# Compressed-attention stage: four-deep score ring, relocated probability buffers, and the wait for the probability stores carried into the attention stage

A Trainium2 kernel in raw Bass, reviewed for correctness before it was run.

## The reference

~~~python
import jax, jax.numpy as jnp
from jax import lax
import numpy as np
D_MODEL = 1024
BATCH = 1
SEQ = 1024
DEPTH = 2
N_MIXERS = 2
NSA_HEADS = 16
NSA_KV_GROUPS = 4
NSA_HEAD_DIM = D_MODEL // NSA_HEADS
NSA_HPG = NSA_HEADS // NSA_KV_GROUPS
NSA_KV_W = NSA_KV_GROUPS * NSA_HEAD_DIM
N_BRANCH = 3
CMP_LEN = 32
CMP_STRIDE = 16
CMP_HIDDEN = NSA_HEAD_DIM
SLC_LEN = 64
SLC_TOPN = 8
WINDOW = 512
Q_BLOCK = 128
FORCE_SCORE = 1.0e4
NEG_BIG = -1.0e30
NSA_SPLITS = [NSA_HEADS * NSA_HEAD_DIM + k * NSA_KV_W for k in range(0, 7)]
NSA_IN_W = NSA_HEADS * NSA_HEAD_DIM + 6 * NSA_KV_W + N_BRANCH * NSA_HEADS
SG_WIDTH = 2 * D_MODEL
SG_GROUPS = 16
SG_GROUP_W = SG_WIDTH // SG_GROUPS
SG_CHUNK = 128
FFN_HIDDEN = 2816
CONV_W = 3
EPS = 1e-6
N_NSA_LAYERS = (DEPTH + 1) // 2
N_SG_LAYERS = DEPTH // 2
kernel_name = "nsa_gmlp_interleaved_convffn_trunk"
def rmsnorm(x, g):
    xf = x.astype(jnp.float32)
    y = xf * lax.rsqrt(jnp.mean(xf * xf, axis=-1, keepdims=True) + EPS)
    return (y * g.astype(jnp.float32)).astype(x.dtype)
def layernorm(x, g, b):
    xf = x.astype(jnp.float32)
    mu = jnp.mean(xf, axis=-1, keepdims=True)
    var = jnp.mean(jnp.square(xf - mu), axis=-1, keepdims=True)
    y = (xf - mu) * lax.rsqrt(var + EPS)
    return (y * g.astype(jnp.float32) + b.astype(jnp.float32)).astype(x.dtype)
def masked_softmax(s, mask):
    s = jnp.where(mask, s.astype(jnp.float32), NEG_BIG)
    m = jnp.max(s, axis=-1, keepdims=True)
    e = jnp.where(mask, jnp.exp(s - m), 0.0)
    den = jnp.sum(e, axis=-1, keepdims=True)
    return e / jnp.maximum(den, 1e-30)
def compress_blocks(k, pe, w1, w2):
    T = k.shape[1]
    n_cmp = (T - CMP_LEN) // CMP_STRIDE + 1
    idx = np.arange(n_cmp)[:, None] * CMP_STRIDE + np.arange(CMP_LEN)[None, :]
    kb = k[:, idx] + pe[None, None, :, None, :]
    kb = jnp.transpose(kb, (0, 1, 3, 2, 4)).reshape(k.shape[0], n_cmp, NSA_KV_GROUPS, CMP_LEN * NSA_HEAD_DIM)
    h = jax.nn.gelu(jnp.einsum('bngf,fh->bngh', kb, w1))
    return jnp.einsum('bngh,hd->bngd', h, w2)
def cmp_to_slc_weights(n_cmp, n_slc):
    cs = np.arange(n_cmp)[:, None] * CMP_STRIDE
    ss = np.arange(n_slc)[None, :] * SLC_LEN
    ov = np.clip(np.minimum(cs + CMP_LEN, ss + SLC_LEN) - np.maximum(cs, ss), 0, None)
    return jnp.asarray(ov.astype(np.float32) / np.float32(CMP_LEN))
def nsa_mixer(x, w_in, cmp_pe, cmp_w1, cmp_w2, w_out):
    B, T, _ = x.shape
    G, HPG, DH = NSA_KV_GROUPS, NSA_HPG, NSA_HEAD_DIM
    scale = DH ** -0.5
    proj = x @ w_in
    q, kc, vc, ks, vs, kw, vw, gl = jnp.split(proj, NSA_SPLITS, axis=-1)
    q = q.reshape(B, T, G, HPG, DH)
    kc, vc, ks, vs, kw, vw = [a.reshape(B, T, G, DH) for a in (kc, vc, ks, vs, kw, vw)]
    gates = jax.nn.sigmoid(gl.astype(jnp.float32)).reshape(B, T, G, HPG, N_BRANCH)
    t = jnp.arange(T)
    kcmp = compress_blocks(kc, cmp_pe[0], cmp_w1[0], cmp_w2[0])
    vcmp = compress_blocks(vc, cmp_pe[1], cmp_w1[1], cmp_w2[1])
    n_cmp = kcmp.shape[1]
    cmp_end = jnp.arange(n_cmp) * CMP_STRIDE + CMP_LEN - 1
    cmp_mask = cmp_end[None, :] <= t[:, None]
    s_cmp = jnp.einsum('btghd,bngd->bghtn', q, kcmp) * scale
    p_cmp = masked_softmax(s_cmp, cmp_mask)
    o_cmp = jnp.einsum('bghtn,bngd->btghd', p_cmp.astype(vcmp.dtype), vcmp)
    n_slc = T // SLC_LEN
    imp = jnp.einsum('bghtn,nj->bgtj', p_cmp, cmp_to_slc_weights(n_cmp, n_slc))
    j = jnp.arange(n_slc)[None, :]
    blk = (t // SLC_LEN)[:, None]
    valid = j <= blk
    forced = (j == 0) | (j == blk) | (j == blk - 1)
    score = jnp.where(valid, imp + jnp.where(forced, FORCE_SCORE, 0.0), -FORCE_SCORE)
    n_sel = min(SLC_TOPN, n_slc)
    _, sel = lax.top_k(score, n_sel)
    ks_blocks = jnp.transpose(ks.reshape(B, n_slc, SLC_LEN, G, DH), (0, 3, 1, 2, 4))
    vs_blocks = jnp.transpose(vs.reshape(B, n_slc, SLC_LEN, G, DH), (0, 3, 1, 2, 4))
    kw_pad = jnp.pad(kw, ((0, 0), (WINDOW, 0), (0, 0), (0, 0)))
    vw_pad = jnp.pad(vw, ((0, 0), (WINDOW, 0), (0, 0), (0, 0)))
    gather = jax.vmap(jax.vmap(lambda blocks, ix: blocks[ix]))
    def block_fn(qb):
        s0 = qb * Q_BLOCK
        tq = s0 + jnp.arange(Q_BLOCK)
        qblk = lax.dynamic_slice_in_dim(q, s0, Q_BLOCK, axis=1)
        sel_b = lax.dynamic_slice_in_dim(sel, s0, Q_BLOCK, axis=2)
        kg = gather(ks_blocks, sel_b).reshape(B, G, Q_BLOCK, n_sel * SLC_LEN, DH)
        vg = gather(vs_blocks, sel_b).reshape(B, G, Q_BLOCK, n_sel * SLC_LEN, DH)
        kpos = (sel_b[..., None] * SLC_LEN + jnp.arange(SLC_LEN)).reshape(B, G, Q_BLOCK, n_sel * SLC_LEN)
        smask = (kpos <= tq[None, None, :, None])[:, :, None]
        s_s = jnp.einsum('bqghd,bgqkd->bghqk', qblk, kg) * scale
        p_s = masked_softmax(s_s, smask).astype(vg.dtype)
        o_s = jnp.einsum('bghqk,bgqkd->bqghd', p_s, vg)
        kwin = lax.dynamic_slice_in_dim(kw_pad, s0, WINDOW + Q_BLOCK, axis=1)
        vwin = lax.dynamic_slice_in_dim(vw_pad, s0, WINDOW + Q_BLOCK, axis=1)
        wpos = s0 - WINDOW + jnp.arange(WINDOW + Q_BLOCK)
        wmask = (wpos[None, :] <= tq[:, None]) & (wpos[None, :] > tq[:, None] - WINDOW) & (wpos[None, :] >= 0)
        s_w = jnp.einsum('bqghd,bkgd->bghqk', qblk, kwin) * scale
        p_w = masked_softmax(s_w, wmask).astype(vwin.dtype)
        o_w = jnp.einsum('bghqk,bkgd->bqghd', p_w, vwin)
        return o_s, o_w
    o_slc, o_win = lax.map(block_fn, jnp.arange(T // Q_BLOCK))
    o_slc = jnp.moveaxis(o_slc, 0, 1).reshape(B, T, G, HPG, DH)
    o_win = jnp.moveaxis(o_win, 0, 1).reshape(B, T, G, HPG, DH)
    o = (gates[..., 0:1] * o_cmp + gates[..., 1:2] * o_slc + gates[..., 2:3] * o_win).astype(x.dtype)
    return o.reshape(B, T, NSA_HEADS * DH) @ w_out
def sg_mixer(x, w_in, ln_g, ln_b, w_sp, b_sp, w_out):
    B, T, _ = x.shape
    z = jax.nn.gelu(x @ w_in)
    u, v = jnp.split(z, 2, axis=-1)
    v = layernorm(v, ln_g, ln_b)
    nc = T // SG_CHUNK
    v = v.reshape(B, nc, SG_CHUNK, SG_GROUPS, SG_GROUP_W)
    causal = jnp.tril(jnp.ones((SG_CHUNK, SG_CHUNK), dtype=bool))
    w = jnp.where(causal[None], w_sp, 0.0).astype(v.dtype)
    mixed = jnp.einsum('gts,bnsgf->bntgf', w, v) + b_sp.T[None, None, :, :, None]
    return (u * mixed.reshape(B, T, SG_WIDTH)) @ w_out
def conv_ffn(x, w_up, conv_w, conv_b, w_down):
    h = x @ w_up
    C = h.shape[-1]
    h = lax.conv_general_dilated(
        h, conv_w.reshape(CONV_W, 1, C).astype(h.dtype), window_strides=(1,),
        padding=[(CONV_W - 1, 0)], dimension_numbers=('NWC', 'WIO', 'NWC'),
        feature_group_count=C) + conv_b
    g, val = jnp.split(h, 2, axis=-1)
    return (jax.nn.silu(g) * val) @ w_down
def setup_inputs(seed: int = 0) -> dict:
    key = jax.random.key(seed)
    ks = jax.random.split(key, 18)
    nrm = jax.random.normal
    f32 = jnp.float32
    D, E, F, DH = D_MODEL, SG_WIDTH, FFN_HIDDEN, NSA_HEAD_DIM
    return {
        "x": nrm(ks[0], (BATCH, SEQ, D), f32),
        "norm_gains": 1.0 + 0.02 * nrm(ks[1], (DEPTH, 4, D), f32),
        "nsa_w_in": nrm(ks[2], (N_NSA_LAYERS, D, NSA_IN_W), f32) * D ** -0.5,
        "nsa_cmp_pe": 0.1 * nrm(ks[3], (N_NSA_LAYERS, 2, CMP_LEN, DH), f32),
        "nsa_cmp_w1": nrm(ks[4], (N_NSA_LAYERS, 2, CMP_LEN * DH, CMP_HIDDEN), f32) * (CMP_LEN * DH) ** -0.5,
        "nsa_cmp_w2": nrm(ks[5], (N_NSA_LAYERS, 2, CMP_HIDDEN, DH), f32) * CMP_HIDDEN ** -0.5,
        "nsa_w_out": nrm(ks[6], (N_NSA_LAYERS, NSA_HEADS * DH, D), f32) * (NSA_HEADS * DH) ** -0.5,
        "sg_w_in": nrm(ks[7], (N_SG_LAYERS, D, 2 * E), f32) * D ** -0.5,
        "sg_ln_g": 1.0 + 0.02 * nrm(ks[8], (N_SG_LAYERS, E), f32),
        "sg_ln_b": 0.02 * nrm(ks[9], (N_SG_LAYERS, E), f32),
        "sg_w_sp": nrm(ks[10], (N_SG_LAYERS, SG_GROUPS, SG_CHUNK, SG_CHUNK), f32) * SG_CHUNK ** -0.5,
        "sg_b_sp": 1.0 + 0.02 * nrm(ks[11], (N_SG_LAYERS, SG_GROUPS, SG_CHUNK), f32),
        "sg_w_out": nrm(ks[12], (N_SG_LAYERS, E, D), f32) * E ** -0.5,
        "ffn_w_up": nrm(ks[13], (DEPTH, D, 2 * F), f32) * D ** -0.5,
        "ffn_conv_w": nrm(ks[14], (DEPTH, CONV_W, 2 * F), f32) * CONV_W ** -0.5,
        "ffn_conv_b": 0.02 * nrm(ks[15], (DEPTH, 2 * F), f32),
        "ffn_w_down": nrm(ks[16], (DEPTH, F, D), f32) * F ** -0.5,
    }
def reference(x, norm_gains, nsa_w_in, nsa_cmp_pe, nsa_cmp_w1, nsa_cmp_w2, nsa_w_out,
              sg_w_in, sg_ln_g, sg_ln_b, sg_w_sp, sg_b_sp, sg_w_out,
              ffn_w_up, ffn_conv_w, ffn_conv_b, ffn_w_down):
    for i in range(DEPTH):
        g = norm_gains[i]
        slot = i // N_MIXERS
        h = rmsnorm(x, g[0])
        if i % N_MIXERS == 0:
            m = nsa_mixer(h, nsa_w_in[slot], nsa_cmp_pe[slot], nsa_cmp_w1[slot],
                          nsa_cmp_w2[slot], nsa_w_out[slot])
        else:
            m = sg_mixer(h, sg_w_in[slot], sg_ln_g[slot], sg_ln_b[slot],
                         sg_w_sp[slot], sg_b_sp[slot], sg_w_out[slot])
        x = x + rmsnorm(m, g[1])
        h = rmsnorm(x, g[2])
        x = x + rmsnorm(conv_ffn(h, ffn_w_up[i], ffn_conv_w[i], ffn_conv_b[i], ffn_w_down[i]), g[3])
    return x
_drawn_inputs = setup_inputs
def setup_inputs(seed=0):
    import zlib
    import numpy as np
    out = dict(_drawn_inputs(seed))
    spreads = {}
    factors = {}
    for name, (base, spread) in spreads.items():
        noise = np.random.default_rng([zlib.crc32(name.encode()), seed]).standard_normal(out[name].shape)
        drawn = base * np.exp(spread * noise) if base else spread * noise
        out[name] = __import__('jax').numpy.asarray(drawn.astype(out[name].dtype))
    for name, factor in factors.items():
        out[name] = (out[name] * factor).astype(out[name].dtype)
    return out
~~~

## The kernel before

This version passed the check below.

Parts that the change does not touch are left out, as marked.

~~~python
from contextlib import ExitStack
import concourse.bass as bass
from concourse import mybir
ALU = mybir.AluOpType
ACT = mybir.ActivationFunctionType
AX = mybir.AxisListType
F32 = mybir.dt.float32
F32R = mybir.dt.float32r
BF16 = mybir.dt.bfloat16
P = 128
D = 1024
T = 1024
NT = T // P
KD = D // P
HALF = 512
EPS = 1e-6
HEADS, GROUPS, DH = 16, 4, 64
HPG = HEADS // GROUPS
SCALE = DH ** -0.5
CMP_LEN, CMP_STRIDE = 32, 16
NCMP = (T - CMP_LEN) // CMP_STRIDE + 1
SLC_LEN, TOPN, WINDOW = 64, 8, 512
NSLC = T // SLC_LEN
FIRST_SEL = TOPN * SLC_LEN // P
FORCE, NEG = 1.0e4, -1.0e30
GATES = 3 * HEADS
KVW = GROUPS * DH
F = 2816
KF = F // P
E = 2 * D
KE = E // P
FM_TILES = (HEADS * DH + 4 * KVW) // P
BASE = 16640
CONST_AT, H_AT, Y_AT, WORK = 0, 4, 68, 100
class Chip:
    def __init__(self, nc, ctx):
        self.nc, self.tensors, self.in_stage = nc, {}, []
        self.banks = ctx.enter_context(nc.psum_tensor("banks", [P, 8, HALF], F32))
# ... lines 39 to 43 left out
        self.gates = self.at("gates", CONST_AT + 1.5, [P, NT, GATES])
        self.hT = [self.at(n, H_AT + 32 * j, [P, KD, T], F32R) for j, n in enumerate(("hT_hi", "hT_lo"))]
        self.y = self.at("y", Y_AT, [P, NT, D])
    def semaphore(self, name):
        self.in_stage.append(self.nc.alloc_semaphore(name=name))
        return self.in_stage[-1]
    def end_stage(self):
        self.nc.clear_and_free_semaphores(self.in_stage)
        self.nc.all_engine_barrier()
        self.in_stage = []
    def at(self, name, kb, shape, dt=F32):
        if name not in self.tensors:
            self.tensors[name] = self.nc.alloc_sbuf_tensor_at(name, shape, dt, offset=BASE + int(kb * 1024))
        return self.tensors[name]
def pair(ap):
# ... lines 59 to 72 left out
class Norm:
    PER_LOAD = 2
    def __init__(self, nc, chip, tag, x_in, x_out=None, post_gain=None, pre_gain=None, y_done=None,
                 x_at=WORK, rest_at=WORK + 32, lag=4, coming=(), coming_after=None):
        sem = lambda n: chip.semaphore(f"{tag}_{n}")
# ... lines 78 to 196 left out
def first_norm_stage(nc, chip, ctx, norm, w_fm):
    coming = [(raw[:], w_fm[c].rearrange("p (k c) -> p k c", k=KD)) for c, raw in enumerate(projection_raw(chip))]
    norm = Norm(nc, chip, coming=coming, **norm)
    filled, cut = (chip.semaphore(f"const_{n}") for n in ("filled", "cut"))
# ... lines 201 to 242 left out
def ffn_stage(nc, chip, ctx, tag, w_up, w_down, conv, norm):
    sem = lambda n: chip.semaphore(f"{tag}_{n}")
    ROUNDS = KF // 2
# ... lines 246 to 453 left out
def gmlp_v_stage(nc, chip, ctx, w_v, v_out, w_u, w_sp):
    sem = lambda n: chip.semaphore(f"v_{n}")
    CHUNKS, PIECES, KP = E // HALF, 4, 2
# ... lines 457 to 582 left out
def gmlp_stage(nc, chip, ctx, w_u, w_down, v_in, ln_g, ln_b, b_sp, norm):
    sem = lambda n: chip.semaphore(f"sg_{n}")
    ROUNDS = KE // 2
# ... lines 586 to 732 left out
                add_down(i, t)
        combine(1, KE - 1)
        dve.wait_ge(y_free, (ROUNDS - 1) * NT + 2)
        norm.vector(dve, before=lambda t: add_down(ROUNDS - 1, t))
    @block.tensor
    def _(pe):
        def gate(c, n):
            pe.wait_ge(up_w_ready, n + 1)
            pe.wait_ge(gelu_done, n)
            feature_major_product(nc, chip, 0, up_hi[c], up_lo[c]).then_inc(u_done, 1)
        def mix(c, n):
            pe.wait_ge(v_loaded[c], (n - c) * 8 + 16)
            pe.wait_ge(mix_biased, n)
            for s in range(NT):
                last = nc.tensor.matmul(banks[:, 2 + s // 4, (s % 4) * P:(s % 4 + 1) * P], vg[c][:, s, :],
                                        w_spT[:, bass.ds(n, 1), :].rearrange("s a t -> s (a t)"), start=True, stop=True)
            last.then_inc(mix_done, 1)
        def up(c, n):
            gate(c, n)
            mix(c, n)
        pe.sem_inc(u_done, 1)
        mix(0, 0)
        pe.wait_ge(rows_loaded, 32)
        pe.wait_ge(sums_kept, 1)
        for g in range(KE):
            last = nc.tensor.matmul(banks[:, 4 + g // 4, (g % 4) * P:(g % 4 + 1) * P], left[:, g * P:(g + 1) * P],
                                    right[:, g * P:(g + 1) * P], start=True, stop=True)
        last.then_inc(spread, 1)
        with pe.Fori(0, ROUNDS - 1) as i:
            up(1, i * 2 + 1)
            up(0, i * 2 + 2)
            down_product(nc, chip, pe, i, p_hi, p_lo, down_hi, down_lo, prod_split, down_w_ready, y_free, down_done)
        up(1, KE - 1)
        down_product(nc, chip, pe, ROUNDS - 1, p_hi, p_lo, down_hi, down_lo, prod_split, down_w_ready, y_free, down_done,
                     a_first=2)
        norm.tensor(pe)
FT_AT, KT_AT, V_AT, SEL_AT, ONEHOT_AT, VC_AT = 68, 116, 148, 164, 166, 174
SLC, WIN = 0, 1
class NsaState:
    def __init__(self, chip):
        self.qT = chip.at("qT", FT_AT, [P, HEADS // 2, T])
        self.cmp_in = chip.at("cmp_in", FT_AT + 32, [P, 2, GROUPS, T // 2])
        self.kT = chip.at("kT", KT_AT, [P, 2, GROUPS, T])
        self.v = chip.at("v_tok", V_AT, [P, NT, 2 * KVW])
        self.selT = chip.at("selT", SEL_AT, [GROUPS * NSLC, T], BF16)
        self.onehot = chip.at("onehot", ONEHOT_AT, [GROUPS * NSLC, GROUPS, T], BF16)
        self.vc = chip.at("vc_split", VC_AT, [NCMP, GROUPS, P], F32R)
def projection_raw(chip):
    return [chip.at(f"proj_raw_{c}", 164 + 4 * j, [P, KD, P]) for j, c in enumerate("ab")]
def nsa_projection_stage(nc, chip, ctx, nsa, w_fm, w_tok):
    sem = lambda n: chip.semaphore(f"proj_{n}")
    loaded, value_loaded = ([sem(f"{n}_{c}") for c in "ab"] for n in ("loaded", "value_loaded"))
    w_hi_done, w_ready, product_done, kept = sem("w_hi_done"), sem("w_ready"), sem("product_done"), sem("kept")
    value_w_hi, value_w_ready = sem("value_w_hi"), sem("value_w_ready")
    raw = projection_raw(chip)
    w_hi = [chip.at(f"proj_hi_{c}", 172 + 8 * j, [P, KD, P], F32R) for j, c in enumerate("ab")]
    w_lo = [chip.at(f"proj_lo_{c}", 176 + 8 * j, [P, KD, P], F32R) for j, c in enumerate("ab")]
    ROUNDS, Q_ROUNDS = FM_TILES // 2, HEADS // 4
    WIDTHS = [KVW, KVW + GATES]
    RAW_AT, HI_AT = (188, 164), (196, 176)
    value_raw = [chip.at(f"proj_value_raw{p}", RAW_AT[p], [P, KD, WIDTHS[p]]) for p in range(2)]
    value_lo = [chip.at(f"proj_value_lo{p}", RAW_AT[p], [P, KD, WIDTHS[p]], F32R) for p in range(2)]
    value_hi = [chip.at(f"proj_value_hi{p}", HI_AT[p], [P, KD, WIDTHS[p]], F32R) for p in range(2)]
    hT_hi, hT_lo = chip.hT
    bank_of = lambda t: (t + 4) % 8
    block = ctx.enter_context(nc.Block())
    @block.sync
    def _(sp):
        def load(c, n):
            sp.dma_start(raw[c][:], w_fm[n].rearrange("p (k c) -> p k c", k=KD)).then_inc(loaded[c], 16)
        def load_values(p):
            sp.dma_start(value_raw[p][:], w_tok[:, KD * KVW * p:KD * (KVW * p + WIDTHS[p])].rearrange(
                "p (k n) -> p k n", k=KD)).then_inc(value_loaded[p], 16)
        load_values(0)
        with sp.Fori(0, ROUNDS - 1) as i:
            for c in range(2):
                sp.wait_ge(w_ready, i * 2 + (c + 1))
                load(c, i * 2 + (c + 2))
        sp.wait_ge(w_ready, FM_TILES)
        sp.wait_ge(product_done, FM_TILES - 1)
        load_values(1)
    @block.scalar
    def _(act):
        def split(c, i, wait=None):
            if wait is not None:
                act.wait_ge(loaded[c], i * 16)
                act.wait_ge(product_done, wait)
            nc.scalar.activation(w_hi[c][:], raw[c][:], ACT.Copy).then_inc(w_hi_done, 1)
        def split_values(p):
            act.wait_ge(value_loaded[p], 16)
            nc.scalar.activation(value_hi[p][:], value_raw[p][:], ACT.Copy).then_inc(value_w_hi, 1)
        def keep(c, i):
            act.wait_ge(product_done, i * 2 + (c + 1))
            nc.scalar.activation(nsa.qT[:, bass.ds(i * 2 + c, 1), :].rearrange("p a t -> p (a t)"),
                                 pair(chip.banks[:, 2 * c:2 * c + 2, :]), ACT.Copy).then_inc(kept, 1)
        def keep_to_compress(c, i):
            act.wait_ge(product_done, i * 2 + (c + 1))
            for g in range(2):
                for parity in range(2):
                    last = nc.scalar.activation(nsa.cmp_in[64 * parity:64 * parity + 64, i - Q_ROUNDS, 2 * c + g, :],
                                                pair(chip.banks[64 * g:64 * g + 64, 2 * c:2 * c + 2, :])[:, parity::2], ACT.Copy)
            last.then_inc(kept, 1)
        def keep_keys(c, i):
            act.wait_ge(product_done, i * 2 + (c + 1))
            for g in range(2):
                for rows in range(2):
                    last = nc.scalar.activation(nsa.kT[64 * rows:64 * rows + 64, i - Q_ROUNDS - 2, 2 * c + g, :],
                                                pair(chip.banks[64 * g:64 * g + 64, 2 * c:2 * c + 2, :]), ACT.Copy)
            last.then_inc(kept, 1)
        def keep_values(p, t):
            act.wait_ge(product_done, FM_TILES + NT * p + t + 1)
            source = chip.banks[:, bank_of(t), 0:WIDTHS[p]]
            last = nc.scalar.activation(nsa.v[:, t, KVW * p:KVW * (p + 1)], source[:, 0:KVW], ACT.Copy)
            if p == 1:
                last = nc.scalar.activation(chip.gates[:, t, :], source[:, KVW:], ACT.Sigmoid)
# ... lines 848 to 857 left out
        for i in range(Q_ROUNDS, ROUNDS):
            for c in range(2):
                if i < Q_ROUNDS + 2:
                    keep_to_compress(c, i)
                else:
                    keep_keys(c, i)
                if i < ROUNDS - 1:
                    split(c, i + 1, wait=i * 2 + c + 1)
        split_values(1)
        for p in range(2):
            for t in range(NT):
                keep_values(p, t)
    @block.gpsimd
    def _(pool):
        with pool.Fori(0, ROUNDS) as i:
            for c in range(2):
                pool.wait_ge(w_hi_done, i * 2 + (c + 1))
                nc.gpsimd.tensor_tensor(w_lo[c][:], raw[c][:], w_hi[c][:].bitcast(F32), ALU.subtract).then_inc(w_ready, 1)
        for p in range(2):
            pool.wait_ge(value_w_hi, p + 1)
            nc.gpsimd.tensor_tensor(value_lo[p][:], value_raw[p][:], value_hi[p][:].bitcast(F32),
                                    ALU.subtract).then_inc(value_w_ready, 1)
    @block.tensor
    def _(pe):
        with pe.Fori(0, ROUNDS) as i:
            for c in range(2):
                pe.wait_ge(w_ready, i * 2 + (c + 1))
                pe.wait_ge(kept, i * 2 + (c + 1))
                feature_major_product(nc, chip, 2 * c, w_hi[c], w_lo[c]).then_inc(product_done, 1)
        for p in range(2):
            pe.wait_ge(value_w_ready, p + 1)
            for t in range(NT):
                if p or t >= 4:
                    pe.wait_ge(kept, 2 + FM_TILES + (t + 1 if p else 0))
                for k in range(KD):
                    for j, (h, w) in enumerate(((hT_hi, value_hi), (hT_hi, value_lo), (hT_lo, value_hi))):
                        last = nc.tensor.matmul(chip.banks[:, bank_of(t), 0:WIDTHS[p]], h[:, k, t * P:(t + 1) * P],
                                                w[p][:, k, :], start=(k == 0 and j == 0), stop=(k == KD - 1 and j == 2))
                last.then_inc(product_done, 1)
def nsa_compressed_stage(nc, chip, ctx, nsa, cmp_pe, cmp_w1, cmp_w2, p_cmp_out):
    sem = lambda n: chip.semaphore(f"cmp_{n}")
    k_loaded, v_loaded, mask_filled, mask_made = (sem(n) for n in ("k_loaded", "v_loaded", "mask_filled", "mask_made"))
    hidden_done, pe_kept, hidden, compressed, kc_ready, vc_hi, vc_ready = (
        sem(n) for n in ("hidden_done", "pe_kept", "hidden", "compressed", "kc_ready", "vc_hi", "vc_ready"))
    scored, biased, topped, expd, masked, inverted, normed, gated = (
        sem(n) for n in ("scored", "biased", "topped", "expd", "masked", "inverted", "normed", "gated"))
    stored = [sem(f"stored{b}") for b in range(2)]
    importance_zeroed, importance_done, step, chosen, sel_turned, sel_kept = (
        sem(n) for n in ("importance_zeroed", "importance_done", "step", "chosen", "sel_turned", "sel_kept"))
    PAIRS, RING, BATCH = CMP_LEN // 2, 3, 2
    BATCHES = (NT - FIRST_SEL) // BATCH
    ORDER = [(FIRST_SEL + s) % NT for s in range(NT)]
    w1 = chip.at("cmp_w1", H_AT, [P, 2, PAIRS, DH])
    w2 = chip.at("cmp_w2", H_AT + 8, [DH, 2, DH])
    pe_in = chip.at("cmp_pe", H_AT + 8.5, [P, 2, PAIRS])
    pe_out = chip.at("cmp_pe_out", H_AT + 8.75, [DH, 2])
    hid = [chip.at(f"cmp_hid_{c}", H_AT + 9 + j, [DH, GROUPS, NCMP]) for j, c in enumerate("kv")]
    kc = chip.at("cmp_k", H_AT + 11, [P, GROUPS, NCMP])
    open_bias = chip.at("cmp_open_bias", H_AT + 12, [P, NT, 64])
    open_mask = chip.at("cmp_open_mask", H_AT + 14, [P, 1, 64])
    valid = chip.at("sel_valid", H_AT + 14.5, [P, NT, NSLC])
    invalid_score = chip.at("sel_invalid", H_AT + 15, [P, NT, NSLC])
    forced = chip.at("sel_forced", H_AT + 15.5, [P, NT, NSLC])
    e = [chip.at(f"cmp_e{b}", H_AT + 16 + 4 * b, [P, HEADS, 64]) for b in range(RING)]
    pg = [chip.at(f"cmp_pg{b}", H_AT + 28 + 4 * b, [P, HEADS, 64]) for b in range(2)]
    negmax, den, inv = (chip.at(f"cmp_{n}", H_AT + 36 + j / 4, [P, RING, HEADS]) for j, n in enumerate(("negmax", "den", "inv")))
    imp = chip.at("cmp_imp", H_AT + 37, [P, NT - FIRST_SEL, GROUPS, 64])
    score, sel = (chip.at(f"cmp_{n}", H_AT + 45 + j, [P, BATCH, GROUPS, NSLC]) for j, n in enumerate(("score", "sel")))
    best = chip.at("cmp_best", H_AT + 47, [P, BATCH, GROUPS, 8])
    banks = chip.banks
    block = ctx.enter_context(nc.Block())
    @block.sync
    def _(sp):
        sp.dma_start(w1[:, 0], cmp_w1[0]).then_inc(k_loaded, 16)
        sp.dma_start(pe_in[:], cmp_pe).then_inc(k_loaded, 16)
        sp.dma_start(w2[:], cmp_w2).then_inc(k_loaded, 16)
        sp.dma_start(w1[:, 1], cmp_w1[1]).then_inc(v_loaded, 16)
        for s, t in enumerate(ORDER):
            sp.wait_ge(gated, s + 1)
            sp.dma_start(p_cmp_out[t * P:(t + 1) * P, :, 0:NCMP], pg[s % 2][:, :, 0:NCMP]).then_inc(stored[s % 2], 16)
        for b in range(2):
            sp.wait_ge(stored[b], 16 * (NT // 2))
    @block.gpsimd
    def _(pool):
        fills = [(open_bias, 0.0), (open_mask, 1.0), (valid, 1.0), (invalid_score, 0.0), (forced, FORCE), (nsa.onehot, 0.0)]
        for m, value in fills:
            nc.gpsimd.memset(m[:], value).then_inc(mask_filled, 1)
        pool.wait_ge(mask_filled, len(fills))
        ended = dict(base=1 - CMP_LEN, pattern=[[P, NT], [-CMP_STRIDE, 64]], channel_multiplier=1)
        begun = dict(base=0, pattern=[[P, NT], [-SLC_LEN, NSLC]], channel_multiplier=1)
        near = dict(base=2 * SLC_LEN - 1, pattern=[[-P, NT], [SLC_LEN, NSLC]], channel_multiplier=-1)
        for m, fill, where in ((open_bias, NEG, ended), (open_mask, 0.0, dict(ended, pattern=[[-CMP_STRIDE, 64]])), (valid, 0.0, begun),
                               (invalid_score, -FORCE, begun), (forced, 0.0, near)):
            nc.gpsimd.affine_select(out=m[:], in_=m[:], compare_op=ALU.is_ge, fill=fill, **where).then_inc(mask_made, 1)
        nc.gpsimd.affine_select(
            out=nsa.onehot[:].rearrange("r g (j k) -> r g j k", k=SLC_LEN),
            in_=nsa.onehot[:].rearrange("r g (j k) -> r g j k", k=SLC_LEN), compare_op=ALU.not_equal, fill=1.0,
            base=0, pattern=[[-NSLC, GROUPS], [-1, NSLC], [0, SLC_LEN]], channel_multiplier=1).then_inc(mask_made, 1)
        pool.wait_ge(mask_made, 6)
        nc.gpsimd.memset(forced[:, :, 0:1], FORCE).then_inc(mask_made, 1)
        for s, t in enumerate(ORDER):
            view = e[s % RING][:, :, 0:NCMP]
            if t == 0:
                pool.wait_ge(expd, s + 1)
                nc.gpsimd.tensor_tensor(view, view, open_mask[:, :, 0:NCMP].broadcast_to([P, HEADS, NCMP]),
                                        ALU.mult).then_inc(masked, 1)
            pool.wait_ge(inverted, s + 1)
            nc.gpsimd.tensor_tensor(view, view, inv[:, s % RING, :].unsqueeze(2).broadcast_to([P, HEADS, NCMP]),
                                    ALU.mult).then_inc(normed, 1)
            pool.wait_ge(normed, s + 1)
            if s >= 2:
                pool.wait_ge(stored[s % 2], 16 * (s // 2))
            gate = chip.gates[:, t, :].rearrange("p (h c) -> p h c", c=3)[:, :, 0:1]
            nc.gpsimd.tensor_tensor(pg[s % 2][:, :, 0:NCMP], view, gate.broadcast_to([P, HEADS, NCMP]),
                                    ALU.mult).then_inc(gated, 1)
    @block.tensor
    def _(pe):
        for j in range(2):
            if j == 0:
                pe.wait_ge(k_loaded, 48)
            else:
                pe.wait_ge(v_loaded, 16)
            for l in range(PAIRS):
                last_pair = l + CMP_STRIDE // 2 * (NCMP - 1) + 1
                nc.tensor.matmul(banks[0:DH, 2 * j, 0:GROUPS * NCMP].rearrange("p (g n) -> p g n", g=GROUPS), w1[:, j, l, :],
                                 nsa.cmp_in[:, j, :, l:last_pair:CMP_STRIDE // 2], start=(l == 0), stop=(l == PAIRS - 1))
                last = nc.tensor.matmul(banks[0:DH, 2 * j + 1, 0:1], w1[:, j, l, :], pe_in[:, j, l:l + 1],
                                        start=(l == 0), stop=(l == PAIRS - 1))
            last.then_inc(hidden_done, 1)
        pe.wait_ge(hidden, 1)
# ... lines 988 to 994 left out
        def scores(s):
            b, t = s % 2, ORDER[s]
            if s >= 2:
                pe.wait_ge(biased, s - 1)
            for j in range(HEADS // 2):
                for a in range(2):
                    rows = slice(64 * a, 64 * a + 64)
                    last = nc.tensor.matmul(banks[:, 2 * b + a, 64 * j:64 * j + NCMP],
                                            nsa.qT[rows, j, t * P:(t + 1) * P], kc[rows, j // 2, :], start=True, stop=True)
            last.then_inc(scored, 1)
        def turn_selection(batch):
            pe.wait_ge(chosen, batch + 1)
            for x in range(BATCH):
                if batch > 0:
                    pe.wait_ge(sel_kept, (batch - 1) * BATCH + x + 1)
                nc.tensor.transpose(banks[0:GROUPS * NSLC, 6 + x % 2, 0:P], sel[:, x].rearrange("p g j -> p (g j)"),
                                    chip.ident[:]).then_inc(sel_turned, 1)
# ... lines 1012 to 1016 left out
    def _(act):
# ... lines 1018 to 1024 left out
        value = banks[0:NCMP, 5, 0:KVW].rearrange("n (g d) -> n g d", d=DH)
        nc.scalar.activation(nsa.vc[:, :, 0:DH], value, ACT.Copy).then_inc(vc_hi, 1)
        def keep_selection(batch):
            for x in range(BATCH):
                t = FIRST_SEL + batch * BATCH + x
                act.wait_ge(sel_turned, batch * BATCH + x + 1)
                nc.scalar.activation(nsa.selT[:, t * P:(t + 1) * P], banks[0:GROUPS * NSLC, 6 + x % 2, 0:P],
                                     ACT.Copy).then_inc(sel_kept, 1)
        for s in range(NT):
            b = s % RING
            act.wait_ge(topped, s + 1)
            for h in range(HEADS):
                view = e[b][:, h, 0:NCMP]
                last = nc.scalar.activation(view, view, ACT.Exp, bias=negmax[:, b, h:h + 1], accum_out=den[:, b, h:h + 1])
# ... lines 1039 to 1042 left out
    def _(dve):
# ... lines 1044 to 1054 left out
        value = banks[0:NCMP, 5, 0:KVW].rearrange("n (g d) -> n g d", d=DH)
        nc.vector.tensor_tensor(nsa.vc[:, :, DH:P], value, nsa.vc[:, :, 0:DH].bitcast(F32), ALU.subtract).then_inc(vc_ready, 1)
        dve.wait_ge(mask_made, 7)
        dve.wait_ge(importance_zeroed, 1)
        def shift(s):
            b, t = s % RING, ORDER[s]
            dve.wait_ge(scored, s + 1)
            if s >= RING:
                dve.wait_ge(gated, s - RING + 1)
                if s - RING < NT - FIRST_SEL:
                    dve.wait_ge(importance_done, s - RING + 1)
            for a in range(2):
                last = nc.vector.scalar_tensor_tensor(
                    out=e[b][:, a:HEADS:2, 0:NCMP],
                    in0=banks[:, 2 * (s % 2) + a, :].rearrange("p (j n) -> p j n", n=64)[:, :, 0:NCMP],
                    scalar=SCALE, in1=open_bias[:, t:t + 1, 0:NCMP].broadcast_to([P, HEADS // 2, NCMP]),
                    op0=ALU.mult, op1=ALU.add)
            last.then_inc(biased, 1)
            dve.wait_ge(biased, s + 1)
            nc.vector.tensor_reduce(negmax[:, b, :], e[b][:, :, 0:NCMP], AX.X, ALU.max, negate=True).then_inc(topped, 1)
        def invert(s):
            b = s % RING
            if ORDER[s] == 0:
                dve.wait_ge(masked, 1)
# ... lines 1079 to 1083 left out
        def weigh(s):
            dve.wait_ge(normed, s + 1)
            nc.vector.tensor_reduce(imp[:, s, :, 0:NCMP], e[s % RING][:, :, 0:NCMP].rearrange("p (g h) n -> p g n h", g=GROUPS),
                                    AX.X, ALU.add).then_inc(importance_done, 1)
        def select(batch):
            mine = slice(batch * BATCH, batch * BATCH + BATCH)
            tiles = slice(FIRST_SEL + batch * BATCH, FIRST_SEL + batch * BATCH + BATCH)
            dve.wait_ge(importance_done, batch * BATCH + BATCH)
            quads = imp[:, mine].rearrange("p t g (j c) -> p (t g) j c", c=4)
            s = score[:].rearrange("p t g j -> p (t g) j")
# ... lines 1094 to 1098 left out
            for m, op in ((forced, ALU.add), (valid, ALU.mult), (invalid_score, ALU.add)):
                then(nc.vector.tensor_tensor(score[:], score[:], m[:, tiles, :].unsqueeze(2).broadcast_to([P, BATCH, GROUPS, NSLC]), op))
            for x in range(BATCH):
                for g in range(GROUPS):
                    last = nc.vector.max(best[:, x, g, :], score[:, x, g, :])
            then(last)
            if batch:
                dve.wait_ge(sel_turned, BATCH * batch)
            for x in range(BATCH):
                for g in range(GROUPS):
                    last = nc.vector.match_replace(sel[:, x, g, :], best[:, x, g, :], score[:, x, g, :], 1e30)
            then(last)
            nc.vector.tensor_scalar(sel[:], sel[:], 1e29, NEG, ALU.is_lt, ALU.mult).then_inc(chosen, 1)
        for s in range(NT + 2):
# ... lines 1113 to 1116 left out
            if 0 <= s - 2 < NT - FIRST_SEL:
                weigh(s - 2)
            if s >= 4 and (s - 3) % BATCH == 0 and (s - 3) // BATCH <= BATCHES:
                select((s - 3) // BATCH - 1)
def attention_plan():
    jobs = [(branch, i) for i in range(NT) for branch in (SLC, WIN)]
# ... lines 1123 to 1128 left out
def nsa_attention_stage(nc, chip, ctx, nsa, p_cmp_in, oT):
    sem = lambda n: chip.semaphore(f"att_{n}")
    jobs, tiles, TILES = attention_plan()
    JOBS, HEAD_JOBS = len(jobs), len(jobs) * HPG
    PARTS, PART_AT = ((0, 2), (2, 4), (4, NT)), (None, 3, 16)
    need = {2 * first: p for p, (first, _) in enumerate(PARTS)}
    LAG = 2
# ... lines 1136 to 1144 left out
    vS = chip.at("att_v", 100, [P, 2, NT, P], F32R)
    pT_hi = [chip.at(f"att_pT_hi{b}", kb, [P, HALF], F32R) for b, kb in enumerate((108, 110, 205.5))]
    pT_lo = [chip.at(f"att_pT_lo{b}", 112 + 2 * b, [P, HALF], F32R) for b in range(2)]
    vc = chip.at("att_vc", 176, [NCMP, P], F32R)
    gates = chip.at("att_gates", 176.5, [P, NT, HPG, 3])
    prob = [chip.at("att_p_slc", 177, [P, HPG, T]), chip.at("att_p_win", 193, [P, HPG, WINDOW + P])]
    pc = [chip.at(f"att_p_cmp{b}", 203 + b, [P, HPG, 64]) for b in range(2)]
    negmax, den, inv = (chip.at(f"att_{n}", 205 + j / 8, [P, 8]) for j, n in enumerate(("negmax", "den", "inv")))
    upper = chip.at("att_upper", VC_AT, [P, HALF])[64:P]
    banks = chip.banks
    block = ctx.enter_context(nc.Block())
    def key_range(branch, i):
        return (0 if branch == SLC else max(0, i - WINDOW // P)) * P, (i + 1) * P
    NARROW = HPG * len([1 for branch, i in jobs if (i + 1) * P <= HALF])
    def first_bank(m):
        return m % 4 if m < NARROW else 2 * (m % 2)
    def slot(m):
        return banks[:, first_bank(m):first_bank(m) + (1 if m < NARROW else 2), :]
    def slot_user(m):
        if m < NARROW:
            return max(m - 4, -1)
        return m - 2 if m - 2 >= NARROW else NARROW - 3 + 2 * (m - NARROW)
    def beside(J, h):
        if J == 0 or h == 0:
            return []
        n = len(tiles[J - 1])
        return tiles[J - 1][n * (h - 1) // (HPG - 1):n * h // (HPG - 1)]
    def walk(score, soften, tile):
        made = 0
        for m in range(HEAD_JOBS):
            J, h = divmod(m, HPG)
            while made < min(max(m + 2, min(m + 4, NARROW)), HEAD_JOBS):
                score(*divmod(made, HPG))
                made += 1
            soften(J, h)
            for n, key in beside(J, h):
                tile(J - 1, n, key)
        for n, key in tiles[JOBS - 1]:
            tile(JOBS - 1, n, key)
    def folds_before(J, n):
        branch, i = jobs[J]
        return i - 1 if branch == SLC and i >= 1 and n == tiles[J][0][0] + LAG else None
    def nothing(*_):
        pass
    def heads(g, m):
        return g * HEAD_JOBS + (m + 2)
    def keys(g, n):
        return g * TILES + (n + 2)
    def queries(g, i):
        return g * NT + (i + 2)
    @block.sync
    def _(sp):
        with sp.Fori(0, GROUPS) as g:
            for i in range(NT):
                before = tiles[2 * (i - 2)][-1][0] if i >= 2 else -1
                sp.wait_ge(turned, keys(g, before))
                sp.dma_start(pc[i % 2][:, :, 0:NCMP], p_cmp_in[i * P:(i + 1) * P, bass.ds(g * HPG, HPG), 0:NCMP]
                             ).then_inc(pc_loaded[i % 2], 16)
    @block.scalar
    def _(act):
        for count in (expd, hi_done, upper_kept):
            act.sem_inc(count, 1)
        with act.Fori(0, GROUPS) as g:
            act.wait_ge(scored, heads(g, -1))
            act.wait_ge(multiplied, keys(g, -1))
            def high_parts(p):
                tokens, tiles_of = slice(PARTS[p][0] * P, PARTS[p][1] * P), slice(*PARTS[p])
                def round_q(a):
                    rows = slice(64 * a, 64 * a + 64)
                    nc.scalar.activation(qS[rows, a:HPG:2, tokens], nsa.qT[rows, bass.ds(g * 2, 2), tokens],
                                         ACT.Copy, scale=SCALE).then_inc(q_hi, 1)
                def round_k():
                    nc.scalar.activation(kS_hi[:, :, tokens], nsa.kT[:, :, bass.ds(g, 1), tokens].rearrange("p b g t -> p b (g t)"),
                                         ACT.Copy).then_inc(k_hi, 1)
                def round_v():
                    for b in range(2):
                        last = nc.scalar.activation(vS[:, b, tiles_of, 0:DH], nsa.v[:, tiles_of, bass.ds(g * DH + b * KVW, DH)], ACT.Copy)
                    last.then_inc(v_hi, 1)
                return [round_k, lambda: round_q(0), lambda: round_q(1), round_v]
            for step in high_parts(0):
                step()
            beside_head = {PART_AT[p] + x: step for p in range(1, len(PARTS)) for x, step in enumerate(high_parts(p))}
            def soften(J, h):
                branch, i = jobs[J]
                m = J * HPG + h
                lo, hi = key_range(branch, i)
                act.wait_ge(maxed, heads(g, m))
                if J >= 2:
                    act.wait_ge(turned, keys(g, tiles[J - 2][-1][0]))
                nc.scalar.activation(prob[branch][:, h, 0:hi - lo], pair(slot(m))[:, 0:hi - lo], ACT.Exp,
                                     bias=negmax[:, m % 8:m % 8 + 1], accum_out=den[:, m % 8:m % 8 + 1]).then_inc(expd, 1)
                if m in beside_head:
                    beside_head[m]()
            def tile(J, n, key):
                rows = P if key is not None else NCMP
                act.wait_ge(turned, keys(g, n))
                act.wait_ge(multiplied, keys(g, max(n - 3, -1)))
                nc.scalar.activation(pT_hi[n % 3][0:rows, :], banks[0:rows, 4 + n % 2, :], ACT.Copy).then_inc(hi_done, 1)
                if folds_before(J, n) is not None:
# ... lines 1244 to 1251 left out
    def _(pool):
        pool.sem_inc(scaled, 1)
        with pool.Fori(0, GROUPS) as g:
            def low_k(p):
                tokens = slice(PARTS[p][0] * P, PARTS[p][1] * P)
                pool.wait_ge(k_hi, g * len(PARTS) + (p + 1))
                nc.gpsimd.tensor_tensor(kS_lo[:, :, tokens], nsa.kT[:, :, bass.ds(g, 1), tokens].rearrange("p b g t -> p b (g t)"),
                                        kS_hi[:, :, tokens].bitcast(F32), ALU.subtract).then_inc(k_lo, 1)
            low_k(0)
# ... lines 1261 to 1273 left out
    def _(dve):
        for count in (maxed, inverted, lo_done, folded):
            dve.sem_inc(count, 1)
        with dve.Fori(0, GROUPS) as g:
# ... lines 1278 to 1280 left out
            dve.wait_ge(multiplied, keys(g, -1))
            nc.vector.tensor_copy(vc[:], nsa.vc[:, bass.ds(g, 1), :].rearrange("n g d -> n (g d)").bitcast(F32)).then_inc(group_copied, 1)
            def low_parts(p):
                tokens, tiles_of = slice(PARTS[p][0] * P, PARTS[p][1] * P), slice(*PARTS[p])
                def low_q(a):
                    own, other = slice(64 * a, 64 * a + 64), slice(64 - 64 * a, P - 64 * a)
                    dve.wait_ge(q_hi, (g * len(PARTS) + p) * 2 + (a + 1))
                    nc.vector.scalar_tensor_tensor(
                        out=qS[other, a:HPG:2, tokens], in0=nsa.qT[own, bass.ds(g * 2, 2), tokens], scalar=SCALE,
                        in1=qS[own, a:HPG:2, tokens].bitcast(F32), op0=ALU.mult, op1=ALU.subtract).then_inc(q_lo, 1)
                def low_v():
                    dve.wait_ge(v_hi, g * len(PARTS) + (p + 1))
                    for b in range(2):
                        last = nc.vector.tensor_tensor(vS[:, b, tiles_of, DH:P], nsa.v[:, tiles_of, bass.ds(g * DH + b * KVW, DH)],
                                                       vS[:, b, tiles_of, 0:DH].bitcast(F32), ALU.subtract)
                    last.then_inc(v_lo, 1)
# ... lines 1297 to 1333 left out
    def _(pe):
        for count in (scored, turned, multiplied):
            pe.sem_inc(count, 1)
        with pe.Fori(0, GROUPS) as g:
            pe.wait_ge(group_copied, g * 2 + 2)
            pending = []
            def score(J, h):
# ... lines 1341 to 1351 left out
                for c, at in enumerate(range(lo, hi, HALF)):
# ... lines 1353 to 1359 left out
                    if choice and at < i * P:
                        width = min(end, i * P) - at
                        last = nc.tensor.matmul(out[:, 0:width], nsa.selT[:, i * P:(i + 1) * P],
                                                nsa.onehot[:, bass.ds(g, 1), at:at + width].rearrange("r g k -> r (g k)"),
                                                start=False, stop=not diagonal)
                    if oldest:
# ... lines 1366 to 1402 left out
def nsa_output_stage(nc, chip, ctx, oT, w_out, norm):
    sem = lambda n: chip.semaphore(f"out_{n}")
# ... lines 1405 to 1467 left out
def build(nc, a, out):
    scratch = lambda name, shape: nc.dram_tensor(name, shape, F32, kind="Internal").ap()
    x_mid = [scratch(f"x_mid{j}", (T, D)) for j in range(3)]
    p_cmp = scratch("p_cmp", (T, HEADS, 64))
    v_normed = scratch("v_normed", (T, E))
    gain = lambda layer, j: a["norm_gains"][4 * layer + j:4 * layer + j + 1, :]
    with ExitStack() as whole:
        chip = Chip(nc, whole)
        nsa = NsaState(chip)
        oT = chip.at("oT", 4, [P, KD, T])
        def stage(build_stage, *args, **kwargs):
# ... lines 1479 to 1481 left out
        stage(first_norm_stage, dict(tag="norm0", x_in=a["x"], pre_gain=gain(0, 0)), a["nsa_w_fm"])
        stage(nsa_projection_stage, nsa, a["nsa_w_fm"], a["nsa_w_tok"])
        stage(nsa_compressed_stage, nsa, a["cmp_pe"], a["cmp_w1"], a["cmp_w2"], p_cmp)
        stage(nsa_attention_stage, nsa, p_cmp, oT)
        stage(nsa_output_stage, oT, a["nsa_w_out"],
              norm=dict(tag="norm1", x_in=a["x"], x_out=x_mid[0], post_gain=gain(0, 1), pre_gain=gain(0, 2),
# ... lines 1488 to 1497 left out
def lay_out(i):
# ... lines 1499 to 1501 left out
    w_in = i["nsa_w_in"][0]
    q, kc, vc, ks, vs, kw, vw, gl = np.split(w_in, [HEADS * DH + k * KVW for k in range(7)], axis=1)
    piece = lambda w: w.reshape(KD, P, -1).transpose(1, 0, 2).reshape(P, -1)
    columns = lambda w: flat(w.reshape(KD, P, -1, P).transpose(2, 1, 0, 3).reshape(-1, P, KD * P))
# ... lines 1506 to 1509 left out
    return {
# ... lines 1511 to 1513 left out
        "nsa_w_tok": flat(np.concatenate([piece(vs), piece(np.concatenate([vw, gl], axis=1))], axis=1)),
        "cmp_pe": flat(i["nsa_cmp_pe"][0].reshape(2, CMP_LEN // 2, P).transpose(2, 0, 1)),
        "cmp_w1": flat(i["nsa_cmp_w1"][0].reshape(2, CMP_LEN // 2, P, DH).transpose(0, 2, 1, 3)),
        "cmp_w2": flat(i["nsa_cmp_w2"][0].transpose(1, 0, 2)),
        "nsa_w_out": i["nsa_w_out"][0],
# ... lines 1519 to 1529 left out
def kernel(**inputs):
# ... lines 1531 to 1535 left out
    args = {name[3:]: nc.dram_tensor(name, v.shape, mybir.dt.from_np(v.dtype), kind="ExternalInput").ap()
            for name, v in arrays.items()}
    out = nc.dram_tensor("out", (T, D), F32, kind="ExternalOutput").ap()
# ... lines 1539 to 1542 left out
~~~

## The change

The change deepens the ring of score buffers in the compressed stage from three to four, so the vector engine can run one token tile further ahead of GpSimd. It also stops the stage from idling at its end for the last stores of gated probabilities to DRAM. The two store semaphores move into `NsaState` so that they survive the stage boundary, and the sync engine waits on them at the head of the attention stage, before its first read of `p_cmp`. The store buffers move to a part of SBUF that the attention stage fills only late.

~~~diff
--- before.py
+++ after.py
@@ -775,8 +775,9 @@
         self.kT = chip.at("kT", KT_AT, [P, 2, GROUPS, T])
         self.v = chip.at("v_tok", V_AT, [P, NT, 2 * KVW])
         self.selT = chip.at("selT", SEL_AT, [GROUPS * NSLC, T], BF16)
         self.onehot = chip.at("onehot", ONEHOT_AT, [GROUPS * NSLC, GROUPS, T], BF16)
+        self.p_cmp_stored = [chip.nc.alloc_semaphore(name=f"p_cmp_stored{b}") for b in range(2)]
         self.vc = chip.at("vc_split", VC_AT, [NCMP, GROUPS, P], F32R)
 def projection_raw(chip):
     return [chip.at(f"proj_raw_{c}", 164 + 4 * j, [P, KD, P]) for j, c in enumerate("ab")]
 def nsa_projection_stage(nc, chip, ctx, nsa, w_fm, w_tok):
@@ -900,12 +901,12 @@
     hidden_done, pe_kept, hidden, compressed, kc_ready, vc_hi, vc_ready = (
         sem(n) for n in ("hidden_done", "pe_kept", "hidden", "compressed", "kc_ready", "vc_hi", "vc_ready"))
     scored, biased, topped, expd, masked, inverted, normed, gated = (
         sem(n) for n in ("scored", "biased", "topped", "expd", "masked", "inverted", "normed", "gated"))
-    stored = [sem(f"stored{b}") for b in range(2)]
+    stored = nsa.p_cmp_stored
     importance_zeroed, importance_done, step, chosen, sel_turned, sel_kept = (
         sem(n) for n in ("importance_zeroed", "importance_done", "step", "chosen", "sel_turned", "sel_kept"))
-    PAIRS, RING, BATCH = CMP_LEN // 2, 3, 2
+    PAIRS, RING, BATCH = CMP_LEN // 2, 4, 2
     BATCHES = (NT - FIRST_SEL) // BATCH
     ORDER = [(FIRST_SEL + s) % NT for s in range(NT)]
     w1 = chip.at("cmp_w1", H_AT, [P, 2, PAIRS, DH])
     w2 = chip.at("cmp_w2", H_AT + 8, [DH, 2, DH])
@@ -917,10 +918,10 @@
     open_mask = chip.at("cmp_open_mask", H_AT + 14, [P, 1, 64])
     valid = chip.at("sel_valid", H_AT + 14.5, [P, NT, NSLC])
     invalid_score = chip.at("sel_invalid", H_AT + 15, [P, NT, NSLC])
     forced = chip.at("sel_forced", H_AT + 15.5, [P, NT, NSLC])
-    e = [chip.at(f"cmp_e{b}", H_AT + 16 + 4 * b, [P, HEADS, 64]) for b in range(RING)]
-    pg = [chip.at(f"cmp_pg{b}", H_AT + 28 + 4 * b, [P, HEADS, 64]) for b in range(2)]
+    e = [chip.at(f"cmp_e{b}", H_AT + kb, [P, HEADS, 64]) for b, kb in enumerate((24, 28, 32, 41))]
+    pg = [chip.at(f"cmp_pg{b}", H_AT + 16 + 4 * b, [P, HEADS, 64]) for b in range(2)]
     negmax, den, inv = (chip.at(f"cmp_{n}", H_AT + 36 + j / 4, [P, RING, HEADS]) for j, n in enumerate(("negmax", "den", "inv")))
     imp = chip.at("cmp_imp", H_AT + 37, [P, NT - FIRST_SEL, GROUPS, 64])
     score, sel = (chip.at(f"cmp_{n}", H_AT + 45 + j, [P, BATCH, GROUPS, NSLC]) for j, n in enumerate(("score", "sel")))
     best = chip.at("cmp_best", H_AT + 47, [P, BATCH, GROUPS, 8])
@@ -934,10 +935,8 @@
         sp.dma_start(w1[:, 1], cmp_w1[1]).then_inc(v_loaded, 16)
         for s, t in enumerate(ORDER):
             sp.wait_ge(gated, s + 1)
             sp.dma_start(p_cmp_out[t * P:(t + 1) * P, :, 0:NCMP], pg[s % 2][:, :, 0:NCMP]).then_inc(stored[s % 2], 16)
-        for b in range(2):
-            sp.wait_ge(stored[b], 16 * (NT // 2))
     @block.gpsimd
     def _(pool):
         fills = [(open_bias, 0.0), (open_mask, 1.0), (valid, 1.0), (invalid_score, 0.0), (forced, FORCE), (nsa.onehot, 0.0)]
         for m, value in fills:
@@ -1193,8 +1192,10 @@
     def queries(g, i):
         return g * NT + (i + 2)
     @block.sync
     def _(sp):
+        for b in range(2):
+            sp.wait_ge(nsa.p_cmp_stored[b], 16 * (NT // 2))
         with sp.Fori(0, GROUPS) as g:
             for i in range(NT):
                 before = tiles[2 * (i - 2)][-1][0] if i >= 2 else -1
                 sp.wait_ge(turned, keys(g, before))
~~~

## The check

The check is the build for the chip, then a run in the instruction-level simulator with its race detector on. The run must end, and the outputs must be finite and agree with the reference within bounds. The ways it can end:

A. it passes
B. a data race: two accesses to the same memory (SBUF, PSUM or DRAM) that nothing orders, a PSUM bank conflict among them
C. a semaphore race: a wait that different increments can meet, or an increment or clear that is not ordered with a wait and can change what the wait sees
D. deadlock or hang: instructions wait on each other for ever, whether the build finds the cycle, the simulator stops, or the run times out
E. NaN or inf turns up in an output or on the way
F. wrong values: finite, but they differ from the reference by more than the check allows
G. a read of memory that was never written or still holds another tile's data, or an access out of bounds
H. the build refuses the kernel: no space, an operand or instruction that the hardware rules do not allow, or a check of the builder such as low-precision accumulation
I. the chip stops the program with an error

## The review, before the run

**SBUF layout, in KB from H_AT.**
- The mask tensors end at 16.
- `pg` takes 16–24. `e` takes 24–36 and 41–45, at 4 KB per buffer.
- `negmax`, `den` and `inv` grow to 4·16·4 = 256 bytes each. That exactly fills their 0.25 KB spacing (36–36.75).
- `imp` is 4·4·64·4 = 4 KB at 37–41, and `score` starts at 45.
- Nothing overlaps, and everything stays inside the dead `hT` area.

**Ring of four.**
- `shift(s)` overwrites `e[s % 4]` and `negmax` after `dve.wait_ge(gated, s - RING + 1)`. `gated` follows `normed`, `inverted` and `expd` for that tile, so the ACT and GpSimd uses are finished.
- The DVE read in `weigh` is covered by `importance_done`. For s = 4..7, s − RING is 0..3, always below 4, so the wait is always taken.
- `weigh(0)` is issued in trip 2, before `shift(4)`. `weigh(3)` is issued in trip 5, before `shift(7)`. The engine therefore does not wait on its own future.
- No ring wait asks for more than the version with three slots had already waited for by that tile, so no new cycle appears.
- `den` and `inv` share the ring index. `exp(s)` follows `topped`, which follows the same `gated` wait.
- Tile t = 0 is s = 4 and uses `e[0]`. Mask, invert and normalise remain chained by `masked` and `inverted`.

**Resources not on the ring.**
- Score banks 0–3 are guarded by `biased`, banks 6 and 7 by `sel_kept`. `pg` is guarded by `stored`, and `imp` has one slot per tile. None of them relied on the depth of three.

**Store semaphores.**
- Each receives four DMA increments of 16. The new wait asks for `16 * (NT // 2)` = 64, which only all four complete DMAs can reach.
- GpSimd's wait at s = 2 is for 16. The DMA for s = 2 is issued only after `gated` reaches 3, so no later increment can satisfy it early. The same holds at 32 and 48.
- They come from `chip.nc.alloc_semaphore`, not `chip.semaphore`, so `end_stage` does not list them for clearing. A late increment meets no clear, and the value survives into the next stage.

**DRAM `p_cmp`.**
- Only SP reads it back. Its waits precede the `Fori`, so every load follows every store.

**Least trusted place: `pg` still being read by DMA after the barrier.**
- The all-engine barrier does not cover these transfers. Any early attention-stage write into absolute 20–28 KB would race.
- At the old address, 32–40 KB, the buffers would have reached past `oT` into space the attention stage probably uses for its q and k copies. The new address lies wholly inside `oT` (4–36 KB), in its chunks 4 and 5.
- With two heads per chunk those chunks belong to group 2, which is late in the loop.
- Even the first fold into `oT` is ordered. SP's reuse wait on `tiles[2 * (i - 2)][-1][0]` indicates that the compressed tile is the last one of the selected job. Fold i − 1 occurs inside the next tile's selected job.
- The chain is store completion, SP wait, `pc` load, `pc_loaded`, transpose, multiply, fold. It also orders the writes if the dynamic chunk index is treated as the whole tensor.
- The other visible attention tensors start at 100 KB.
- The hidden allocations should be `qS`, `kS_hi` and `kS_lo`. At 16 + 8 + 8 KB they fill 36–68 exactly, clear of `pg`. The old `e` space they reuse is quiet after the barrier.

**Numerics and initialisation.**
- The arithmetic is unchanged. Every new slot is written before it is read, and only columns 0..62 are touched.

**Remaining doubt.** The hidden attention allocations are inferred from sizes. The two semaphores also stay at 64 at the end of the kernel, which matters only if the build objects to that.

A 0.88, B 0.05, C 0.02, D 0.02, E 0.003, F 0.01, G 0.007, H 0.007, I 0.003

Forecast: A.

## The result

The version passed the check.

## An earlier try

An earlier version of this change read memory that it had not written, or went out of bounds:

~~~text
RuntimeError: Attempt to read data for sbuf tensor cmp_pg1_1095 (id: 57) accessed memory that's potentially conflicting with
  - att_q_1765 (line 56, 
~~~

From that version to this one:

~~~diff
--- before.py
+++ after.py
@@ -913,20 +913,20 @@
     pe_in = chip.at("cmp_pe", H_AT + 8.5, [P, 2, PAIRS])
     pe_out = chip.at("cmp_pe_out", H_AT + 8.75, [DH, 2])
     hid = [chip.at(f"cmp_hid_{c}", H_AT + 9 + j, [DH, GROUPS, NCMP]) for j, c in enumerate("kv")]
     kc = chip.at("cmp_k", H_AT + 11, [P, GROUPS, NCMP])
     open_bias = chip.at("cmp_open_bias", H_AT + 12, [P, NT, 64])
     open_mask = chip.at("cmp_open_mask", H_AT + 14, [P, 1, 64])
     valid = chip.at("sel_valid", H_AT + 14.5, [P, NT, NSLC])
     invalid_score = chip.at("sel_invalid", H_AT + 15, [P, NT, NSLC])
     forced = chip.at("sel_forced", H_AT + 15.5, [P, NT, NSLC])
-    e = [chip.at(f"cmp_e{b}", H_AT + kb, [P, HEADS, 64]) for b, kb in enumerate((16, 20, 24, 41))]
-    pg = [chip.at(f"cmp_pg{b}", H_AT + 28 + 4 * b, [P, HEADS, 64]) for b in range(2)]
+    e = [chip.at(f"cmp_e{b}", H_AT + kb, [P, HEADS, 64]) for b, kb in enumerate((24, 28, 32, 41))]
+    pg = [chip.at(f"cmp_pg{b}", H_AT + 16 + 4 * b, [P, HEADS, 64]) for b in range(2)]
     negmax, den, inv = (chip.at(f"cmp_{n}", H_AT + 36 + j / 4, [P, RING, HEADS]) for j, n in enumerate(("negmax", "den", "inv")))
     imp = chip.at("cmp_imp", H_AT + 37, [P, NT - FIRST_SEL, GROUPS, 64])
     score, sel = (chip.at(f"cmp_{n}", H_AT + 45 + j, [P, BATCH, GROUPS, NSLC]) for j, n in enumerate(("score", "sel")))
     best = chip.at("cmp_best", H_AT + 47, [P, BATCH, GROUPS, 8])
     banks = chip.banks
     block = ctx.enter_context(nc.Block())
     @block.sync
     def _(sp):
         sp.dma_start(w1[:, 0], cmp_w1[0]).then_inc(k_loaded, 16)
~~~

## Which parts matter

Each of these was run through the same check:

- the change without its part at lines 904 to 907 (from `stored = [sem(f"stored{b}") for b in range(2)]`) of the kernel before: failed with a semaphore race ("SemaphoreRace: Pool (I-1754) clears semaphore 121:cmp_stored0 from 64 to 0 but is not ordered after these increments of it, which may then land after it: /   SP (I-1123) (incremented it to 64)")
- the change without its part at lines 938 to 939 (from `for b in range(2):`) of the kernel before: passed the check

## Why

**What changed hands at the stage boundary.** SP no longer waits for the stores at the end of the compressed stage. By count, GpSimd's last waits inside the stage, `pool.wait_ge(stored[s % 2], 16 * (s // 2))`, ask for 48 at s = 6 and at s = 7. The fourth store on each semaphore is therefore the one that can still be running when the stage ends. Three things must survive that: the semaphore, the source buffer and the DRAM data.

**The semaphore.** `end_stage` clears everything in `in_stage`, and `chip.semaphore` puts its semaphores there. The new pair comes from `chip.nc.alloc_semaphore` in `NsaState`, so it is not on that list. The run without lines 904 to 907 shows the slip. Stage-owned `stored` failed with "clears semaphore 121:cmp_stored0 from 64 to 0 but is not ordered after these increments". The 64 is exactly the fourth store. That part also holds the `RING` edit, but the message concerns only the semaphore.

**The source buffer.** A store reads `pg` by DMA, and the all-engine barrier does not wait for it. The earlier try shows this. With `pg` at `H_AT + 28 + 4 * b`, `pg[1]` lies at 36–40 KB, past the end of `oT` (4–36 KB). Its read was refused as potentially conflicting with `att_q`.

The passing version puts `pg` at `H_AT + 16 + 4 * b`, which is 20–28 KB. This lies inside `oT`, in its chunks 4 and 5.

The attention stage appears to write `oT` only as results come out. SP first passes `sp.wait_ge(nsa.p_cmp_stored[b], 16 * (NT // 2))` and only then loads `pc`, from which the compressed tile is made. The fold lines that complete this chain are left out, so the exact ordering is inferred. The pass shows that the simulator found no conflict there.

The buffers now at the old address, `e` at 28–40 KB, are used by compute engines alone. Their work is finished at the barrier.

**The DRAM data.** In the code shown, only SP reads `p_cmp` back. Each semaphore gets four increments of 16, so 64 needs all four stores, and the waits stand before the `Fori`. Removing these waits was not run.

**Early satisfaction of a wait.** On one semaphore a new store is issued only after `gated` reaches s + 1. GpSimd raises that only after waiting for the previous store on the same semaphore. One store per semaphore is in flight, so no other store's increments can fill a count.

**The ring of four.** `shift(s)` waits for `gated` of tile s − 4, and for `importance_done` where that tile is weighed. The four `e` buffers lie at offsets 24–36 and 41–45 from `H_AT`. `imp` sits at 37–41 and `score` starts at 45. `negmax`, `den` and `inv` are 256 bytes each, which exactly fills their spacing of 0.25 KB. A ring of five would make `negmax` run into `den` and `den` into `inv` (not run).

**What the evidence does not settle.** The run that kept the waits at lines 938 to 939 also passed, so deleting them is not needed for correctness. It is meant to remove a stall. No timing is shown, for that or for the deeper ring. None of the runs shown has the ring edit by itself.

## On a chip

The Trainium skill's page "DMA: Bandwidth & Descriptors" says that data has landed once a DMA's full increment has arrived, and that a semaphore must be 0 at its first DMA use. The first supports the waits for 64. The visible code leaves the two `p_cmp_stored` semaphores at 64, and nothing shown tells whether they are back at 0 before a second execution on a chip.

## The review in hindsight

The forecast was right. The deciding step was to treat `pg` as "still being read by DMA after the barrier" and to compare its address with what the next stage writes. The review worked out that the old address would "have reached past `oT` into space the attention stage probably uses for its q and k copies". The earlier try failed on exactly that, with `cmp_pg1` against `att_q`.

It also saw why the semaphores had to leave the stage's list: "`end_stage` does not list them for clearing". The run without that part confirms it.

One point to note is the naming of the hazard. The review said an early write into 20–28 KB "would race" and put the largest share of its remaining weight on B. In the earlier try, where `pg[1]` lay at 36–40 KB, the simulator reported the same kind of overlap as a refused read of conflicting memory, which is ending G and got 0.007. The fold order and the hidden allocations were inferred because their lines are left out, and the review said so for the allocations.

## What to carry to other kernels

When a wait for a DMA is moved from the end of one stage into the next, check three things: that the semaphore is not cleared at the boundary, that the next stage does not write the buffer the DMA still reads, and that the wait stands before the first use of the data. An all-engine barrier does not cover an SP DMA in flight that no engine has waited for, as the earlier try showed. Compute the byte range of each such buffer and compare it with every tensor the next stage places there, including one that begins only a few KB further on.
